# SSM table preparation: direct-term matmuls handled for two blocks per PSUM bank, an in-place complex product for the B tables, double-buffered `cl`, and rescheduled `sT`/`sB` stores

A Trainium2 kernel in Tile, reviewed for correctness before it was run.

## The reference

~~~python
import math
import jax, jax.numpy as jnp
from jax import lax
import numpy as np
D_MODEL = 1024
BATCH = 1
SEQ = 512
DEPTH = 2
N_MIXERS = 2
N_HEADS = 16
HEAD_DIM = D_MODEL // N_HEADS
Q_BLOCK = 128
SSM_GROUP = 16
N_GROUPS = D_MODEL // SSM_GROUP
STATE = 64
D_FF = ((8 * D_MODEL // 3 + 127) // 128) * 128
CONV_W = 3
N_ATTN = (DEPTH + 1) // 2
N_SSM = DEPTH // 2
EPS = 1e-6
DT_MIN = 1e-3
DT_MAX = 1e-1
kernel_name = "hybrid_stickbreak_s5_convffn_adaln"
def rms_norm(x, g):
    xf = x.astype(jnp.float32)
    y = xf * lax.rsqrt(jnp.mean(xf * xf, axis=-1, keepdims=True) + EPS)
    return (y * g.astype(jnp.float32)).astype(x.dtype)
def modulate(h, shift, scale):
    return h * (1 + scale[:, None, :]) + shift[:, None, :]
def stick_breaking_attention(h, w_qkv, w_o):
    b, s, d = h.shape
    q, k, v = jnp.split(h @ w_qkv, 3, axis=-1)
    to_heads = lambda t: t.reshape(b, s, N_HEADS, HEAD_DIM).transpose(0, 2, 1, 3)
    q, k, v = to_heads(q), to_heads(k), to_heads(v)
    kf = k.astype(jnp.float32)
    vf = v.astype(jnp.float32)
    n_blk = s // Q_BLOCK
    qb = q.reshape(b, N_HEADS, n_blk, Q_BLOCK, HEAD_DIM).transpose(2, 0, 1, 3, 4)
    key_pos = jnp.arange(s)
    scale = HEAD_DIM ** -0.5
    def block(args):
        q_blk, blk_idx = args
        q_pos = blk_idx * Q_BLOCK + jnp.arange(Q_BLOCK)
        z = jnp.einsum('bhqd,bhkd->bhqk', q_blk.astype(jnp.float32), kf) * scale
        mask = key_pos[None, :] < q_pos[:, None]
        log_beta = jax.nn.log_sigmoid(z)
        log_1mb = jnp.where(mask, jax.nn.log_sigmoid(-z), 0.0)
        suffix = lax.cumsum(log_1mb, axis=3, reverse=True) - log_1mb
        w = jnp.where(mask, jnp.exp(log_beta + suffix), 0.0)
        o = jnp.einsum('bhqk,bhkd->bhqd', w, vf)
        return o.astype(h.dtype)
    o = lax.map(block, (qb, jnp.arange(n_blk)))
    o = o.transpose(1, 0, 3, 2, 4).reshape(b, s, d)
    return o @ w_o
def s5_ssm(h, w_in, a_re, a_im, log_dt, b_re, b_im, c_re, c_im, d_skip, w_glu, b_glu, w_o):
    b, s, d = h.shape
    u = h @ w_in
    uf = u.astype(jnp.float32)
    ug = uf.reshape(b, s, N_GROUPS, SSM_GROUP)
    lam = lax.complex(a_re.astype(jnp.float32), a_im.astype(jnp.float32))
    dt = jnp.exp(log_dt.astype(jnp.float32))[:, None]
    lam_bar = jnp.exp(lam * dt)
    b_mat = lax.complex(b_re.astype(jnp.float32), b_im.astype(jnp.float32))
    b_bar = ((lam_bar - 1) / lam)[..., None] * b_mat
    bu = jnp.einsum('gph,bsgh->bsgp', b_bar, ug.astype(jnp.complex64))
    a_seq = jnp.broadcast_to(lam_bar, (1, s, N_GROUPS, STATE))
    def combine(e1, e2):
        a1, x1 = e1
        a2, x2 = e2
        return a2 * a1, a2 * x1 + x2
    _, states = lax.associative_scan(combine, (a_seq, bu), axis=1)
    c_mat = lax.complex(c_re.astype(jnp.float32), c_im.astype(jnp.float32))
    y = jnp.einsum('ghp,bsgp->bsgh', c_mat, states).real.reshape(b, s, d)
    y = (y + d_skip.astype(jnp.float32) * uf).astype(h.dtype)
    z = jax.nn.gelu(y)
    g = z * jax.nn.sigmoid(z @ w_glu + b_glu)
    return g @ w_o
def conv_ffn(h, w_up, conv_w, conv_b, w_down):
    up = h @ w_up
    up = lax.conv_general_dilated(
        up, conv_w[:, None, :], window_strides=(1,), padding=[(CONV_W - 1, 0)],
        dimension_numbers=('NWC', 'WIO', 'NWC'), feature_group_count=2 * D_FF) + conv_b
    gate, val = jnp.split(up, 2, axis=-1)
    return (jax.nn.silu(gate) * val) @ w_down
def setup_inputs(seed: int = 0) -> dict:
    key = jax.random.key(seed)
    ks = iter(jax.random.split(key, 40))
    nrm = lambda shape, std: jax.random.normal(next(ks), shape, jnp.float32) * std
    D, G, P, H, F = D_MODEL, N_GROUPS, STATE, SSM_GROUP, D_FF
    n_idx = jnp.arange(P, dtype=jnp.float32)
    inp = {}
    inp["x"] = nrm((BATCH, SEQ, D), 1.0)
    inp["c"] = nrm((BATCH, D), 1.0)
    inp["norm_mix"] = 1.0 + nrm((DEPTH, D), 0.02)
    inp["norm_ffn"] = 1.0 + nrm((DEPTH, D), 0.02)
    inp["w_mod"] = nrm((DEPTH, D, 6 * D), 0.5 * D ** -0.5)
    inp["b_mod"] = nrm((DEPTH, 6 * D), 0.02)
    inp["w_qkv"] = nrm((N_ATTN, D, 3 * D), D ** -0.5)
    inp["w_o_attn"] = nrm((N_ATTN, D, D), D ** -0.5)
    inp["w_in_ssm"] = nrm((N_SSM, D, D), D ** -0.5)
    inp["a_re"] = -0.5 + nrm((N_SSM, G, P), 0.01)
    inp["a_im"] = math.pi * n_idx + nrm((N_SSM, G, P), 0.01)
    inp["log_dt"] = jax.random.uniform(next(ks), (N_SSM, G), jnp.float32,
                                       math.log(DT_MIN), math.log(DT_MAX))
    inp["b_re"] = nrm((N_SSM, G, P, H), (2 * H) ** -0.5)
    inp["b_im"] = nrm((N_SSM, G, P, H), (2 * H) ** -0.5)
    inp["c_re"] = nrm((N_SSM, G, H, P), (2 * P) ** -0.5 * 4.0)
    inp["c_im"] = nrm((N_SSM, G, H, P), (2 * P) ** -0.5 * 4.0)
    inp["d_skip"] = nrm((N_SSM, D), 1.0)
    inp["w_glu"] = nrm((N_SSM, D, D), D ** -0.5)
    inp["b_glu"] = nrm((N_SSM, D), 0.02)
    inp["w_o_ssm"] = nrm((N_SSM, D, D), D ** -0.5)
    inp["w_up"] = nrm((DEPTH, D, 2 * F), D ** -0.5)
    inp["conv_w"] = nrm((DEPTH, CONV_W, 2 * F), CONV_W ** -0.5)
    inp["conv_b"] = nrm((DEPTH, 2 * F), 0.02)
    inp["w_down"] = nrm((DEPTH, F, D), F ** -0.5)
    inp["norm_out"] = 1.0 + nrm((D,), 0.02)
    inp["w_fin"] = nrm((D, 2 * D), 0.5 * D ** -0.5)
    inp["b_fin"] = nrm((2 * D,), 0.02)
    return inp
def reference(x, c, norm_mix, norm_ffn, w_mod, b_mod, w_qkv, w_o_attn, w_in_ssm,
              a_re, a_im, log_dt, b_re, b_im, c_re, c_im, d_skip, w_glu, b_glu, w_o_ssm,
              w_up, conv_w, conv_b, w_down, norm_out, w_fin, b_fin):
    c_act = jax.nn.silu(c)
    for i in range(DEPTH):
        mod = c_act @ w_mod[i] + b_mod[i]
        sh1, sc1, g1, sh2, sc2, g2 = jnp.split(mod, 6, axis=-1)
        h = modulate(rms_norm(x, norm_mix[i]), sh1, sc1)
        j = i // N_MIXERS
        if i % N_MIXERS == 0:
            y = stick_breaking_attention(h, w_qkv[j], w_o_attn[j])
        else:
            y = s5_ssm(h, w_in_ssm[j], a_re[j], a_im[j], log_dt[j], b_re[j], b_im[j],
                       c_re[j], c_im[j], d_skip[j], w_glu[j], b_glu[j], w_o_ssm[j])
        x = x + g1[:, None, :] * y
        h = modulate(rms_norm(x, norm_ffn[i]), sh2, sc2)
        x = x + g2[:, None, :] * conv_ffn(h, w_up[i], conv_w[i], conv_b[i], w_down[i])
    fin = c_act @ w_fin + b_fin
    sh, sc = jnp.split(fin, 2, axis=-1)
    return modulate(rms_norm(x, norm_out), sh, sc)
_drawn_inputs = setup_inputs
def setup_inputs(seed=0):
    import zlib
    import numpy as np
    out = dict(_drawn_inputs(seed))
    spreads = {}
    factors = {'norm_mix': 8.0,
     'norm_ffn': 7.087,
     'a_re': 64.0,
     'b_im': 2.688,
     'c_im': 2.677,
     'b_glu': 64.0,
     'conv_b': 7.45,
     'norm_out': 8.333,
     'b_re': 2.978,
     'c_re': 2.949,
     'b_fin': 2.902}
    for name, (base, spread) in spreads.items():
        noise = np.random.default_rng([zlib.crc32(name.encode()), seed]).standard_normal(out[name].shape)
        drawn = base * np.exp(spread * noise) if base else spread * noise
        out[name] = __import__('jax').numpy.asarray(drawn.astype(out[name].dtype))
    for name, factor in factors.items():
        out[name] = (out[name] * factor).astype(out[name].dtype)
    return out
~~~

## The kernel before

This version passed the check below.

Parts that the change does not touch are left out, as marked.

~~~python
import math
from contextlib import ExitStack, contextmanager
from itertools import count
import concourse.bass as bass
import concourse.tile as tile
from concourse import mybir
F32 = mybir.dt.float32
F32R = mybir.dt.float32r
BF16 = mybir.dt.bfloat16
I32 = mybir.dt.int32
AF = mybir.ActivationFunctionType
ALU = mybir.AluOpType
PSUM = bass.MemoryType.PSUM
DRAM = bass.MemoryType.DRAM
P = 128
T = 512
D = 1024
KD = D // P
F = 2816
NF = F // P
NH = 16
HD = 64
NG = 64
NPAIR = NG // 2
GROUPS = (8, 8, 6)
CH = 8
NC = T // CH
EPS = 1e-6
NW = 5
STATK = 0
STATN = 2
HEADK = 5
HEADS = 1
HEADW = (9, 10, 11, 12)
UPRE = 12
NACC = 6
NIDLE = (5, 2, 5)
USTG = (6, 7)
BGU = 2
PACE = 6.0
NHOLD = 2
APIN = 7
FILL = (7, 8, 13, 16)
FILL0 = (8, 10, 12, 14)
FILL7 = (6, 9, 12, 15)
TST = (0, 2, 3)
FINK = 4
FINV = (0, 2, 3, 6)
FINP = slice(0, 192), slice(192, 384)
FINT = 1
FORD = (0, 1, 2, 3, 4, 5, 7, 6)
NGLU = 5
NU = 4
NPRE = 3
KPRE = 5
NWT = 6
TAIL = 3
QK = 'kq'
BGA = 3
ZM = ((1, 0), (1, 1), (3, 0), (3, 1))
TAUX = 7
CACT = (0, 4)
_COLS = [("c0", KD), ("norm_mix", 2 * KD), ("norm_ffn", 2 * KD), ("b_mod", 96), ("norm_out", KD),
         ("b_fin", 16), ("b_glu", KD), ("conv_w", 2 * 3 * 2 * NF), ("conv_b", 2 * 2 * NF),
         ("d_skip", KD), ("log_dt", NPAIR), ("a_re", NPAIR), ("a_im", NPAIR)]
_OFF = {}
# ... lines 67 to 70 left out
NSMALL = _n
NMOD = _OFF["conv_w"]
OUT_SHAPE = (2, D * T // 2)
# ... lines 74 to 76 left out
def _trunk(ctx, tc, I, out, tap):
    nc = tc.nc
    V, S, G, PE, SP = nc.vector, nc.scalar, nc.gpsimd, nc.tensor, nc.sync
    def pool(name, bufs=1, **kw):
        return ctx.enter_context(tc.tile_pool(name=name, bufs=bufs, **kw))
# ... lines 82 to 91 left out
    def bank(p=None, name="ps"):
        p = p or mm
        return p.tile([P, 512], F32, tag="b", name=name)
    x = [xp.tile([P, T], F32, tag=f"x{k}", name=f"x{k}") for k in range(KD)]
    small = cp.tile([P, NSMALL], F32, tag="small", name="small")
    consts = cp.tile([P, 272], F32, tag="consts", name="consts")
    gctx = ExitStack()
    gvp = gctx.enter_context(tc.tile_pool(name="gemv", bufs=1, side="right"))
    cact = gvp.tile([P, D], F32, tag="cact", name="cact")
    crow = wp.tile([P, D], F32, tag="wraw", bufs=3, name="crow")[0:1, :]
    SP.dma_start(crow, I["c"])
    crows = wp.tile([P, D], F32, tag="wraw", bufs=3, name="crows")
# ... lines 104 to 108 left out
    ones = cp.tile([P, P], F32, tag="ones", name="ones")
    V.memset(ones, 1.0)
    V.memset(crows, 0.0)
    epst = cp.tile([P, 1], F32, tag="epst", name="epst")
    V.memset(epst, EPS)
    maskb = cp.tile([P, T], BF16, tag="maskb", name="maskb")
    def sm(name, i=0, n=KD):
        o = _OFF[name] + i
        return small[:, o:o + n]
# ... lines 118 to 123 left out
    def load_w(src, n=D, name="w", own=None, lined=False):
        raw = wp.tile([P, D], F32, tag="wraw", bufs=3, name=name + "_r")
# ... lines 126 to 133 left out
        if own:
            wh, wl = (own.tile([P, D], F32R, tag=name + g, name=name + g) for g in ("_h", "_l"))
        else:
            wh = wp.tile([P, D], F32R, tag="wH", bufs=NW, name=name + "_h")
            wl = wp.tile([P, D], F32R, tag="wL", bufs=NW, name=name + "_l")
# ... lines 139 to 150 left out
    def head_w(srcs, nm):
        hx = ExitStack()
        own = hx.enter_context(tc.tile_pool(name=f"hw{nm}", bufs=1, side="right", reuse_waits="tile"))
# ... lines 154 to 158 left out
    raw = cp.tile([P, 112], F32, tag="modraw", name="modraw")
    mod = cp.tile([P, 112], F32, tag="mod", name="mod")
    G.memset(raw, 0.0)
    def gemv_step(col, pinned=True, w=None, load=True, lined=False, queue=SP, hold=ExitStack):
        if w is None:
            third = pin.get("third")
            if third and next(third[1]) % 3 == 2:
                w = third[0].tile([P, D], F32, tag="wg3", bufs=1, name=f"wg{col}")
            else:
                w = gvp.tile([P, D], F32, tag="wg", bufs=2, name=f"wg{col}")
# ... lines 169 to 195 left out
    def scale_of(name, l, base):
        a = cp.tile([P, KD], F32, tag=f"A{name}{l}", name=f"A{name}{l}")
        V.scalar_tensor_tensor(a, mod[:, base:base + KD], 1.0, sm(name, l * KD), ALU.add, ALU.mult)
        return a
    HALF = (slice(0, T // 2), slice(T // 2, T))
    FULL = slice(0, T)
    def new_acc():
        return np_.tile([P, T], F32, tag="acc", bufs=1, name="acc")
    def acc_sq(acc, k, cr=FULL):
        if k == 0:
            S.activation(acc[:, cr], x[0][:, cr], AF.Square)
        else:
            sq = np_.tile([P, T], F32, tag="sq", bufs=2, name="sq")
            pin["sq"] = S.activation(sq[:, cr], x[k][:, cr], AF.Square)
            V.tensor_tensor(acc[:, cr], acc[:, cr], sq[:, cr], ALU.add)
    def rstd_new(acc):
        dg = np_.tile([P, T], F32, tag="dg", bufs=1, name="dg")
        return dict(acc=acc, ps=bank(aux, "stat"), dg=dg, bc=dg)
    def sqrt_table():
        warm = np_.tile([P, 64], F32, tag="warm", bufs=1, name="warm")[:, 0:1]
        tc.keep_in_program_order(S.activation(warm, ones[:, 0:1], AF.Abs_reciprocal_sqrt))
    def rstd_y(R, cr, pinned=False, more=(), between=lambda: None, ahead=False, w=1):
# ... lines 218 to 227 left out
        v, y, t = (np_.tile([P, 4 * w], F32, tag=g, bufs=2, name=g)[:, :t1 - t0] for g, w in (("nv", 1), ("ny", 4), ("ntm", 1)))
# ... lines 229 to 234 left out
    def rstd_stat(R, cr, pinned=False):
# ... lines 236 to 239 left out
        t = np_.tile([P, T], F32, tag="sq", bufs=2, name="ntw")[:, :cr.stop - cr.start]
# ... lines 241 to 244 left out
    def new_h():
        hh = [hp_.tile([P, T], F32R, tag=f"hH{k}", name=f"hH{k}") for k in range(KD)]
        hl = [hp_.tile([P, T], F32R, tag=f"hL{k}", name=f"hL{k}") for k in range(KD)]
# ... lines 248 to 250 left out
    def norm_tile(h, k, bc, a, b, cr=FULL, pinned=False, first=None, mid=None):
        n = cr.stop - cr.start
        t = np_.tile([P, T], F32, tag="nt1", bufs=2, name="nt1")[:, :n]
        u = np_.tile([P, T], F32, tag="nt2", bufs=1, name="nt2")[:, :n]
# ... lines 255 to 304 left out
    def out_proj(wsrc, rhs, gcol, acc2, nm, tail=TAIL, perm=False, n=D, after=lambda: None, part=(), last=None, head=None, getw=None, step=lambda: None, early={}):
# ... lines 306 to 308 left out
        getw = getw or (lambda mt: early[mt] if mt in early else load_w(wsrc(mt), n=n, name=f"{nm}{mt}"))
        def cols(ap, cr):
            return half_cols(ap, cr) if perm and cr != FULL else ap[:, cr]
        def run(ps, w, cr, mid={}, k0=0, pinned=False):
# ... lines 313 to 341 left out
        R = rstd_new(acc2)
# ... lines 343 to 360 left out
    def ffn(l, R, prep=None, last=None, hook=lambda: None):
# ... lines 362 to 365 left out
        with ExitStack() as fc:
            fp = fc.enter_context(tc.tile_pool(name=f"ffn{l}", bufs=1, reuse_waits="tile"))
# ... lines 368 to 382 left out
            def conv(i, s, ps):
                mt = s * NF + i
                ca = fp.tile([P, T], F32, tag=f"ca{s}", bufs=2, name=f"ca{s}")
# ... lines 386 to 392 left out
            def unit_out(i, j, pss, nxt=lambda: None):
                cg = conv(i, 0, pss[0])
                nxt()
                m = bank(aux if i < 2 else mm, "gm") if prep else fp.tile([P, T], F32, tag="gm", bufs=1, name="gm")
# ... lines 397 to 401 left out
                gh = fp.tile([P, T], F32R, tag=f"gH{j}", name=f"gH{i}")
                gl = fp.tile([P, T], F32R, tag=f"gL{j}", name=f"gL{i}")
# ... lines 404 to 415 left out
            for gi, gn in enumerate(GROUPS):
# ... lines 417 to 420 left out
                if gi == 0:
# ... lines 422 to 430 left out
                    warm = np_.tile([P, 64], F32, tag="warm", bufs=1, name="warms")[:, 0:1]
# ... lines 432 to 466 left out
    def attention(acc, sq7):
        with ExitStack() as av_, ExitStack() as ac:
            vp = av_.enter_context(tc.tile_pool(name="attnv", bufs=1, reuse_waits="tile"))
            otile = lambda i, nm: vp.tile([P, T], F32, tag=f"o{i}", name=nm)
            wgs = vp.tile([P, 4, D], F32, tag="vn", name="wgs")
# ... lines 472 to 478 left out
            a = cp.tile([P, KD], F32, tag="Amix0", name="Amix0")
            def loads(k):
                for v in (1, 0):
                    wload(v, k)
                raw = wp.tile([P, D], F32, tag="wraw", bufs=3, name=f"wv{k}_r")
# ... lines 484 to 486 left out
            def high(k):
                w = [wp.tile([P, D], F32R, tag=f"w{g.upper()}", bufs=NW, name=f"wv{k}_{g}") for g in "hl"]
# ... lines 489 to 508 left out
            R = rstd_new(acc)
            R["bc"] = {0: bank(aux, "rbc"), T // 2: bank(name="rbc")}
            rb = np_.tile([P, T], F32, tag="sq", bufs=2, name="rb")
            raw0 = wp.tile([P, D], F32, tag="wraw", bufs=3, name="wv0_r")
# ... lines 513 to 515 left out
            wv0 = [wp.tile([P, D], F32R, tag=f"w{g.upper()}", bufs=NW, name=f"wv0_{g}") for g in "hl"]
# ... lines 517 to 538 left out
            nt = np_.tile([P, T], F32, tag="nt1", bufs=2, name="nt1_0")
            af = np_.tile([P, T], F32, tag="nt2", bufs=1, name="nt2_0")
# ... lines 541 to 556 left out
            HI, LO = ((0, 0), (0, 1)), ((1, 0),)
# ... lines 558 to 606 left out
            vn = vp.tile([P, 4, D], F32, tag="vn", name="vn")
# ... lines 608 to 615 left out
            warm = np_.tile([P, 64], F32, tag="warm", bufs=1, name="warm")[:, 0:1]
            pe_pin(S.activation(warm, ones[:, 0:1], AF.Sigmoid))
            ap = ac.enter_context(tc.tile_pool(name="attn", bufs=1, reuse_waits="tile"))
            pin["third"] = ap, count()
            kz = [[ap.tile([P, T], F32R, tag=f"kz{b}{h2}", name=f"kz{b}{h2}") for h2 in range(2)] for b in range(2)]
# ... lines 621 to 645 left out
            def proj(pr, todo=None):
# ... lines 647 to 656 left out
                def evict(s, ps):
                    lo, hi = slice(0, HD), slice(HD, P)
                    if s:
                        kl = kz[pr % 2]
                        st = [ap.tile([P, T], F32R, tag=g, bufs=2, name=f"{g}{pr}") for g in ("kA", "kB")]
                    else:
                        st = [np_.tile([P, T], F32, tag=g, bufs=2, name=f"q_{g}{pr}").bitcast(F32R) for g in ("sq", "nt1")]
# ... lines 664 to 675 left out
            def z_row(pr, i, order=free):
# ... lines 677 to 688 left out
                for h2 in range(2):
                    om = ap.tile([P, n], F32, tag=f"om{i}", bufs=2, name="om")
# ... lines 691 to 694 left out
            def t_grp(pr, gi, order=free):
                js = ((0,), (1,), (2, 3))[gi]
                for h2 in range(2):
# ... lines 698 to 703 left out
                    t = ap.tile([P, T], F32, tag="wT", bufs=NWT, name="wT")
# ... lines 705 to 707 left out
            def av(pr, js, order=free):
                if 0 in js:
                    po[pr] = bank(name=f"o{pr}")
                for j in js:
                    for h2 in range(2):
                        src = wT[pr, h2, min(j, 2)]
                        src = src[:, 256:384] if j == 3 else src[:, :T - j * P]
                        hd = (2 * pr + h2) * HD
                        pe_pin(PE.matmul(po[pr][h2 * HD:(h2 + 1) * HD, j * P:], vn[:, j, hd:hd + HD], src, start=j == 0, stop=j == 3))
                if 3 in js and pr >= 6:
                    S.activation(oh[pr], po[pr], AF.Copy)
                    V.tensor_tensor(ol[pr], po[pr], oh[pr].bitcast(F32), ALU.subtract)
                elif 3 in js:
                    o = otile(pr, f"oT{pr}")
                    order("S", lambda: S.activation(o, po[pr], AF.Copy))
                    tap(f"o{pr}", o)
                    oT[pr] = o
            def window(pr, units, fill=FILL, hooks={}):
                n, done = len(units), 0
                pv = pr - 1
                for st, share in enumerate(fill):
# ... lines 729 to 800 left out
            def o_tiles(k):
                oh[k], ol[k] = (hp_.tile([P, T], F32R, tag=f"h{g}{k}", name=f"o{g}{k}") for g in "HL")
            def o_split(k, order=follow):
                o_tiles(k)
                order("S", lambda: S.activation(oh[k], oT[k], AF.Copy))
                order("V", lambda: V.tensor_tensor(ol[k], oT[k], oh[k].bitcast(F32), ALU.subtract))
            def out_w(mt):
                part.append([load_w(wsrc(mt), name=f"wo{mt}", lined=True), None])
            def out_w2():
                out_w(1)
# ... lines 811 to 814 left out
            def wo_unit(mt, k):
                if not k:
                    part[mt][1] = bank(name=f"wo{mt}")
                if oh[k] is None:
                    o_split(k)
# ... lines 820 to 832 left out
            R = out_proj(wsrc, list(zip(oh, ol)), mcol(0, 2, 0), acc2, "wo", part=[(w, ps, 7) for w, ps in part], early=early,
                         head=([up_src(0, q, s) for q in range(2) for s in range(2)], "upo"))
        return R
    sB = dram.tile([8, P, 2, 512], F32, tag="sB", name="sB")
    sC = dram.tile([8, P, 8, P], F32, tag="sC", name="sC")
    sT = dram.tile([8, P, 8, P], F32, tag="sT", name="sT")
    sR = dram.tile([8, P, 2, 256], F32, tag="sR", name="sR")
    sL = dram.tile([2, 8, NPAIR * P], F32, tag="sL", name="sL")
    decay = cp.tile([P, NPAIR], F32, tag="decay", name="decay")
    def ssm_prep(fc):
        pp = fc.enter_context(tc.tile_pool(name="prep", bufs=1, reuse_waits="tile"))
        E = G
        def cmul(orr, oi, ar, ai, br, bi, t1, t2, e=E):
            e.tensor_tensor(t1, ar, br, ALU.mult)
            e.tensor_tensor(t2, ai, bi, ALU.mult)
            e.tensor_tensor(orr, t1, t2, ALU.subtract)
            e.tensor_tensor(t1, ar, bi, ALU.mult)
            e.tensor_tensor(t2, ai, br, ALU.mult)
            e.tensor_tensor(oi, t1, t2, ALU.add)
        def bcast(ap, n):
            return ap.rearrange("p (q o) -> p q o", o=1).to_broadcast([P, ap.shape[1], n])
        def gen():
            pw = pp.tile([P, 2, 9, NPAIR], F32, tag="pw", name="pw")
            npi = pp.tile([P, 9, NPAIR], F32, tag="npi", name="npi")
            fr, fi = (pp.tile([P, NPAIR], F32, tag=g, name=g) for g in ("fr", "fi"))
            tc1 = ExitStack()
            pt_ = tc1.enter_context(tc.tile_pool(name="prept", bufs=1, reuse_waits="tile"))
            def v32(tag, n=NPAIR, dt=F32):
                return pt_.tile([P, n], dt, tag=tag, name=tag)
            def expo(dst, src):
                xx, k, r, p = (v32(f"e{q}") for q in range(4))
                ki = v32("eki", dt=I32)
                MAGIC = 12582912.0
                V.tensor_scalar(xx, src, -87.0, 88.0, ALU.max, ALU.min)
                V.tensor_scalar(k, xx, 1.4426950408889634, MAGIC, ALU.mult, ALU.add)
                V.tensor_scalar(k, k, MAGIC, None, ALU.subtract)
                V.scalar_tensor_tensor(r, k, -0.693145751953125, xx, ALU.mult, ALU.add)
                V.scalar_tensor_tensor(r, k, -1.4286068203094173e-06, r, ALU.mult, ALU.add)
                cs = [1 / 5040, 1 / 720, 1 / 120, 1 / 24, 1 / 6, 0.5, 1.0]
                V.tensor_scalar(p, r, cs[0], None, ALU.mult)
                for c in cs[1:]:
                    V.scalar_tensor_tensor(p, p, c, r, ALU.add, ALU.mult)
                V.tensor_scalar(k, k, 8388608.0, 127.0 * 8388608.0, ALU.mult, ALU.add)
                V.tensor_copy(ki, k)
                V.scalar_tensor_tensor(dst, p, 1.0, ki.bitcast(F32), ALU.add, ALU.mult)
            are, aim = sm("a_re", 0, NPAIR), sm("a_im", 0, NPAIR)
            dt, mag, ph = v32("dt"), v32("mag"), v32("ph")
            expo(dt, sm("log_dt", 0, NPAIR))
            V.tensor_tensor(ph, are, dt, ALU.mult)
            expo(mag, ph)
# ... lines 883 to 885 left out
            NA = 9
            an, k, co, si = (pt_.tile([P, NA, NPAIR], F32, tag=g, name=g) for g in ("an", "sk", "co", "si"))
            for q in range(NA):
                V.tensor_scalar(an[:, q, :], ph, float(1 << q), None, ALU.mult)
            MAGIC = 12582912.0
            V.tensor_scalar(k, an, 0.15915494309189535, MAGIC, ALU.mult, ALU.add)
            V.tensor_scalar(k, k, MAGIC, None, ALU.subtract)
            for c in (-6.28125, -0.0019350051879882812, -3.019916050561233e-07):
                V.scalar_tensor_tensor(an, k, c, an, ALU.mult, ALU.add)
# ... lines 895 to 901 left out
            for q in range(4):
                for ri, u in enumerate((co, si)):
                    V.tensor_tensor(pw[:, ri, 1 << q, :], mag, u[:, q, :], ALU.mult)
                if q < 3:
                    V.tensor_tensor(mag, mag, mag, ALU.mult)
            V.tensor_copy(decay, mag)
            tmp, tmp2 = (pt_.tile([P, 3, NPAIR], F32, tag=g, name=g) for g in ("c1", "c2"))
            for n, base in ((1, 2), (3, 4)):
                m0, m1 = (pw[:, ri, base:base + 1, :].to_broadcast([P, n, NPAIR]) for ri in range(2))
                cmul(pw[:, 0, base + 1:base + 1 + n, :], pw[:, 1, base + 1:base + 1 + n, :], pw[:, 0, 1:1 + n, :], pw[:, 1, 1:1 + n, :], m0, m1, tmp[:, :n, :], tmp2[:, :n, :])
            E.tensor_scalar(npi, pw[:, 1], -1.0, 0.0, ALU.mult, ALU.add)
            den, lr, t1, t2 = v32("den"), v32("lr"), v32("ft1"), v32("ft2")
            V.tensor_scalar(lr, pw[:, 0, 1, :], 1.0, None, ALU.subtract)
            li = pw[:, 1, 1, :]
            V.tensor_tensor(t1, are, are, ALU.mult)
            V.tensor_tensor(t2, aim, aim, ALU.mult)
            V.tensor_tensor(den, t1, t2, ALU.add)
            V.reciprocal(den, den)
            V.tensor_tensor(t1, lr, are, ALU.mult)
            V.tensor_tensor(t2, li, aim, ALU.mult)
            V.tensor_tensor(fr, t1, t2, ALU.add)
            V.tensor_tensor(fr, fr, den, ALU.mult)
            V.tensor_tensor(t1, li, are, ALU.mult)
            V.tensor_tensor(t2, lr, aim, ALU.mult)
            V.tensor_tensor(fi, t1, t2, ALU.subtract)
            V.tensor_tensor(fi, fi, den, ALU.mult)
            yield
            yield
            lf = pt_.tile([P, 2, 8, NPAIR], F32, tag="lf", name="lf")
            lt1, lt2 = (pt_.tile([P, 8, NPAIR], F32, tag=g, name=g) for g in ("lt1", "lt2"))
            f0, f1 = (f.rearrange("p (o q) -> p o q", o=1).to_broadcast([P, 8, NPAIR]) for f in (fr, fi))
            cmul(lf[:, 0, ::-1, :], lf[:, 1, ::-1, :], pw[:, 0, :8, :], pw[:, 1, :8, :], f0, f1, lt1, lt2)
            yield
            yield
            def lf_out():
                pt = bank(aux, "ptl")
                for m in range(4):
                    pe_pin(PE.transpose(pt[:, m * P:(m + 1) * P], lf[:, m // 2, m % 2 * 4:m % 2 * 4 + 4, :].rearrange("p a q -> p (a q)"), ident))
                lt = pt_.tile([P, 4, P], F32, tag="lt", name="lt")
                S.activation(lt.rearrange("p m n -> p (m n)"), pt, AF.Copy)
                SP.dma_start(sL.rearrange("r (s a) (q n) -> (a q) (r s) n", s=2, n=P), lt)
            HP = NPAIR // 2
            for hb in range(2):
                ps_ = slice(hb * HP, (hb + 1) * HP)
                tb = pt_.tile([P, 2, HP, NC], F32, tag="tb", name="tb")
                tt = pt_.tile([P, 2, HP, 32], F32, tag="tt", name="tt")
                E.memset(tb[:, 0, :, 0:1], 1.0)
                E.memset(tb[:, 1, :, 0:1], 0.0)
                for q in range(6):
                    n = 1 << q
                    e0, e1 = bcast(co[:, 3 + q, ps_], n), bcast(si[:, 3 + q, ps_], n)
                    cmul(tb[:, 0, :, n:2 * n], tb[:, 1, :, n:2 * n], tb[:, 0, :, :n], tb[:, 1, :, :n], e0, e1, tt[:, 0, :, :n], tt[:, 1, :, :n])
                    if q > 3:
                        yield
                        yield
                    if hb == 0 and q == 4:
                        lf_out()
                for ri in range(2):
                    G.dma_start(sR[hb * 4:(hb + 1) * 4, :, ri, :].rearrange("b p n -> p b n"), tb[:, ri].rearrange("p (b q) c -> p b (q c)", b=4))
            tc1.close()
            tc2 = ExitStack()
            pb = tc2.enter_context(tc.tile_pool(name="prepb", bufs=1, reuse_waits="tile"))
            kza = pb.tile([P, 2, 112 + P], F32, tag="kz", name="kz")
            bda = pb.tile([P, 2, 2, 4, 32], F32, tag="bd", name="bd")
            E.memset(kza[:, :, :112], 0.0)
            E.memset(bda, 0.0)
            t1 = pb.tile([P, 4 * 144], F32, tag="t1", name="t1")
            t2 = pb.tile([P, 4 * 144], F32, tag="t2", name="t2")
            bb = pb.tile([P, 2, NPAIR, 16], F32, tag="bb", name="bb")
            ball = pb.tile([P, 2, NPAIR, 16], F32, tag="bl", name="ball")
            for ri in range(2):
                G.dma_start(ball[:, ri].rearrange("p a b -> p (a b)"), I[("b_re", "b_im")[ri]])
            def v3(t):
                return t[:, :512].rearrange("p (q o) -> p q o", o=16)
            cmul(bb[:, 0], bb[:, 1], ball[:, 0], ball[:, 1], bcast(fr, 16), bcast(fi, 16), v3(t1), v3(t2))
            yield
            yield
            yield
            def direct(bi, bd, cl):
                pk = bank(aux, f"pk{bi}")
                for ri in range(2):
                    for q in range(4):
                        pe_pin(PE.matmul(pk[q * 32:(q + 1) * 32, :P], bd[:, ri, q, :], cl[:, ri, q, 0:8, :].rearrange("p a h -> p (a h)"), start=ri == 0, stop=ri == 1))
                kz = kza[:, bi % 2, :]
                S.activation(kz[:, 112:], pk[:, :P], AF.Copy)
                V.scalar_tensor_tensor(kz[:, 112:128], delta, sm("d_skip", bi, 1), kz[:, 112:128], ALU.mult, ALU.add)
            def t_out(bi, js):
                kz = kza[:, bi % 2, :]
                for j in js:
                    held(sT[bi].rearrange("(h j) g c -> j g h c", j=8)[j], kz[:, 112 - 16 * j:240 - 16 * j])
            def held(out, in_):
                tc.keep_in_program_order(SP.dma_start(out, in_))
            def load_bl(bi):
                put = held if bi else G.dma_start
                lam = pb.tile([P, 2, 512], F32, tag="lam", name="lam")
                bt = pb.tile([P, 2, 512], F32, tag="bt", name="bt")
                cs = slice(bi * 512, (bi + 1) * 512)
                for ri in range(2):
                    put(lam[:, ri, :], sL[ri, :, cs].rearrange("(o j) x -> o j x", o=1).to_broadcast([16, 8, 512]))
                    put(bt[:, ri, :], I[("b_reT", "b_imT")[ri]][:, cs].rearrange("h (o x) -> h o x", o=1).to_broadcast([16, 8, 512]))
                return lam, bt
            def cl_out(bi, cl):
                for ri in range(2):
                    for g2 in range(2):
                        held(sC[bi, ri * 64:ri * 64 + 64].rearrange("n (q g) c -> g n q c", g=2)[g2],
                             cl[g2 * 64:g2 * 64 + 64, ri, :, 1:, :].rearrange("n q a h -> n q (a h)"))
            owe = None
            nxt = load_bl(0)
            for bi in range(8):
                qs = slice(bi * 4, bi * 4 + 4)
                bl = pb.tile([P, 2, 512], F32, tag="bl", name="bl")
                lam, bt = nxt
                cmul(bl[:, 0], bl[:, 1], lam[:, 0], lam[:, 1], bt[:, 0], bt[:, 1], t1[:, :512], t2[:, :512])
                yield
                if owe:
                    cl_out(bi - 1, owe[2])
                    direct(*owe)
                bc = pb.tile([P, 2, 4, 16], F32, tag="bc", name="bc")
                for ri in range(2):
                    held(bc[:, ri].rearrange("p a b -> p (a b)"), I[("c_re", "c_im")[ri]][:, bi * 64:(bi + 1) * 64])
                yield
                cl = pb.tile([P, 2, 4, 9, 16], F32, tag="cl", name="cl")
                def v4(t):
                    return t[:, :4 * 144].rearrange("p (q a h) -> p q a h", q=4, a=9)
                def cpv(ap):
                    v = ap[:, :, qs].rearrange("p a q -> p q a")
                    return v.rearrange("p q (a o) -> p q a o", o=1).to_broadcast([P, 4, 9, 16])
                def cv(ri):
                    return bc[:, ri].rearrange("p q (o h) -> p q o h", o=1).to_broadcast([P, 4, 9, 16])
                E.tensor_tensor(v4(t1), cv(0), cpv(pw[:, 0]), ALU.mult)
                E.tensor_tensor(v4(t2), cv(1), cpv(npi), ALU.mult)
                E.tensor_tensor(cl[:, 0], v4(t1), v4(t2), ALU.add)
                E.tensor_tensor(v4(t1), cv(0), cpv(npi), ALU.mult)
                E.tensor_tensor(v4(t2), cv(1), cpv(pw[:, 0]), ALU.mult)
                E.tensor_tensor(cl[:, 1], v4(t1), v4(t2), ALU.subtract)
                bd = bda[:, bi % 2]
                for g2 in range(2):
                    rr = slice(g2 * 64, g2 * 64 + 64)
                    E.tensor_copy(bd[rr, :, :, g2 * 16:g2 * 16 + 16], bb[rr, :, qs, :])
                if owe:
                    t_out(bi - 1, range(4))
                owe = bi, bd, cl
                yield
                held(sB[bi].rearrange("p r n -> p (r n)"), bl.rearrange("p r n -> p (r n)"))
                if bi < 7:
                    nxt = load_bl(bi + 1)
                if bi:
                    t_out(bi - 1, range(4, 8))
                yield
            cl_out(7, owe[2])
            direct(*owe)
            t_out(7, range(8))
            tc2.close()
        g = gen()
# ... lines 1056 to 1063 left out
    sU = dram.tile([8, CH, P, NC], F32, tag="sU", name="sU")
    sV = dram.tile([T + 1, D], F32, tag="sV", name="sV")
    def ssm(R):
# ... lines 1067 to 1069 left out
        with ExitStack() as zc:
            zp = zc.enter_context(tc.tile_pool(name="ssz", bufs=1, reuse_waits="tile"))
            zf = [zp.tile([P, T], F32, tag=f"z{k}", name=f"z{k}") for k in range(KD)]
            blk = [dict() for _ in range(8)]
            with ExitStack() as sc:
                tp = sc.enter_context(tc.tile_pool(name="sst", bufs=1, reuse_waits="tile"))
                def load_scan(bi):
                    d = blk[bi]
                    d["B"] = tp.tile([P, 2, 512], F32, tag="pB", bufs=2, name="pB")
                    d["R"] = tp.tile([P, 2, 256], F32, tag="pR", bufs=2, name="pR")
                    for g, src in (("B", sB), ("R", sR)):
                        follow("P", lambda: SP.dma_start(d[g].rearrange("p r n -> p (r n)"), src[bi].rearrange("p r n -> p (r n)")))
                def load_out(bi):
                    d = blk[bi]
                    d["T"] = tp.tile([P, 8, P], F32, tag="pT", bufs=2, name="pT")
                    d["C"] = tp.tile([P, 8, P], F32, tag="pC", bufs=2, name="pC")
# ... lines 1086 to 1091 left out
                hx, ws = pin["hw"]
                hd = [(ws[bi], bank(name=f"u{bi}")) for bi in range(4)]
                head_mm(R, h, a, b, hd)
                hx.close()
                sp = sc.enter_context(tc.tile_pool(name="ssm", bufs=1, reuse_waits="tile"))
                dense = []
                def run(n):
                    for q in range(min(n, len(dense))):
                        dense.pop(0)()
                def mm(*q, **kw):
                    pe_pin(PE.matmul(*q, **kw))
                def u_out(bi, ps):
                    d = blk[bi]
                    ut = sp.tile([P, CH, NC], F32, tag="ut", bufs=2, name="ut")
                    S.activation(ut, ps.rearrange("p (c j) -> p j c", j=CH), AF.Copy)
                    (S if bi < 4 else G).dma_start(sU[bi].rearrange("j p c -> p j c"), ut)
                    u = d["u"] = sp.tile([P, 8, NC], F32, tag="u", bufs=NU, name="u")
# ... lines 1109 to 1113 left out
                rhos = [sp.tile([P, 4, NC], F32, tag=f"rho{q}", name=f"rho{q}") for q in range(2)]
                sts = [sp.tile([P, 8, NC], F32, tag=f"st{q}", name=f"st{q}") for q in range(2)]
# ... lines 1116 to 1118 left out
                def st_scan(bi):
                    d = blk[bi]
                    u = d["u"]
                    rho = rhos[bi % 2]
                    S.activation(rho[:, :, 1:], decay[:, bi * 4:bi * 4 + 4].rearrange("p (q o) -> p q o", o=1).to_broadcast([P, 4, NC - 1]), AF.Copy)
                    pv = bank(aux, name=f"pv{bi}")
                    for q in range(4):
                        for ri in range(2):
                            for g2 in range(2):
                                mm(pv[g2 * 64:g2 * 64 + 64, ri * 256 + q * 64:ri * 256 + q * 64 + 64],
                                   d["B"][:, ri, q * P + g2 * 64:q * P + g2 * 64 + 64], u[:, 2 * q + g2, :], start=True, stop=True)
                    R = d["R"]
                    v2 = pv.rearrange("p (r n) -> p r n", r=2)
                    cosb, sinb = (R[:, q:q + 1, :].to_broadcast([P, 2, 256]) for q in range(2))
                    rho = rho.rearrange("p q c -> p (q c)")
                    def tmp(tag, bufs=1):
                        return sp.tile([P, 2, 256], F32, tag=tag, bufs=bufs, name=tag)
                    m1, m2, vr = tmp("m1", 2), tmp("m2"), tmp("vr")
                    V.tensor_tensor(m1, v2, cosb, ALU.mult)
                    V.tensor_tensor(m2, v2[:, ::-1, :], sinb, ALU.mult)
                    for ri in range(2):
                        V.tensor_tensor(m1[:, ri], m1[:, ri], m2[:, ri], (ALU.add, ALU.subtract)[ri])
                        V.tensor_tensor_scan(vr[:, ri], rho, m1[:, ri], 0.0, ALU.mult, ALU.add)
                    s1, s2 = tmp("m1", 2), tmp("m2")
                    V.tensor_tensor(s1, vr, cosb, ALU.mult)
                    V.tensor_tensor(s2, vr[:, ::-1, :], sinb, ALU.mult)
                    for ri in range(2):
                        pin["comb"] = V.tensor_tensor(s1[:, ri], s1[:, ri], s2[:, ri], (ALU.subtract, ALU.add)[ri])
                    d["s1"] = s1
                    if not bi:
                        st_state(bi)
                def st_state(bi, pins=()):
# ... lines 1151 to 1153 left out
                    with behind_head(pins):
                        for ri in range(2):
                            for g2 in range(2):
                                S.activation(st[ri * 64:ri * 64 + 64].rearrange("p (q g) c -> p q g c", g=2)[:, :, g2, 1:],
                                             s1[g2 * 64:g2 * 64 + 64, ri].rearrange("p (q c) -> p q c", q=4)[:, :, :NC - 1], AF.Copy)
                def st_out(bi):
                    d = blk[bi]
                    u, st = d["u"], d["st"]
                    py = bank(aux, name=f"py{bi}")
                    for src, tab in ((u, "T"), (st, "C")):
                        for q in range(4):
# ... lines 1165 to 1167 left out
                    yn = d["yn"] = sp.tile([P, 8, 4, 16], F32, tag="yn", bufs=2, name="yn")
                    ins = S.activation(yn.rearrange("p i q h -> p q i h"), py.rearrange("p (q i h) -> p q i h", q=4, i=8), AF.Copy)
                    if bi < 7:
                        st_state(bi + 1, [ins])
                def st_tr(bi):
                    yn = blk[bi]["yn"]
                    for i in range(4):
                        pe_pin(PE.transpose(pz[:, i * P:(i + 1) * P], yn[:, 2 * i:2 * i + 2].rearrange("p i q h -> p (i q h)"), ident))
                    for i in range(2):
                        for g2 in range(2):
# ... lines 1178 to 1180 left out
                def u_units(bi):
                    with behind_head(pin["head"][HEADW[bi - 4]]):
                        w = load_w(I["w_in"][bi * P:(bi + 1) * P, :], name=f"win{bi}")
                    ps = bank(name=f"u{bi}")
                    def unit(k):
                        mm3(ps, wk(w, k), (h[0][k], h[1][k]), k == 0, k == KD - 1, True)
# ... lines 1187 to 1189 left out
                def glu_units(k):
                    with behind_head([u_loads]):
                        w = load_w(I["w_gluk"][k * P:(k + 1) * P, :], n=NGLU * P, name=f"wglk{k}")
                    S.activation(zh[0][k], zf[k], AF.Copy)
                    pin["low"] = V.tensor_tensor(zh[1][k], zf[k], zh[0][k].bitcast(F32), ALU.subtract)
                    dense.extend(lambda mt=mt: mm3(gb[mt], wk(w, mt), (zh[0][k], zh[1][k]), k == 0, k == KD - 1, True) for mt in range(NGLU))
# ... lines 1196 to 1235 left out
            gp = zc.enter_context(tc.tile_pool(name="ssg", bufs=1, reuse_waits="tile"))
            gz = []
            for mt in range(KD):
# ... lines 1239 to 1245 left out
                sg = gp.tile([P, T], F32, tag="sg", bufs=2, name="sgl")
                S.activation(sg, ps, AF.Sigmoid, bias=sm("b_glu", mt, 1))
                V.tensor_tensor(zf[mt], sg, zf[mt], ALU.mult)
                gh = gp.tile([P, T], F32R, tag=f"gzH{mt}", name=f"gzH{mt}")
                gl = gp.tile([P, T], F32R, tag=f"gzL{mt}", name=f"gzL{mt}")
# ... lines 1251 to 1256 left out
            R = out_proj(lambda mt: I["w_os"][mt * P:(mt + 1) * P, :], gz, mcol(1, 2, 0), acc2, "wos", perm=True, after=lambda: bg(min(1, sum(q[0] is not None for q in bgq) - 24)),
# ... lines 1258 to 1260 left out
    warm0 = np_.tile([P, 64], F32, tag="warm", bufs=1, name="warm")[:, 0:1]
# ... lines 1262 to 1275 left out
    for k in range(KD):
        sq = acc if k == 0 else np_.tile([P, T], F32, tag=("sq", "nt1")[k % 2], bufs=2, name="sq")
# ... lines 1278 to 1284 left out
    R = attention(acc, sq)
    for k in range(KD):
        tap(f"x1_{k}", x[k])
    R = ffn(0, R, prep=ssm_prep)
    for k in range(KD):
        tap(f"x2_{k}", x[k])
    R = ssm(R)
# ... lines 1292 to 1294 left out
    H = T // 2
    out_t = out[0].rearrange("(d t) -> d t", t=H)
    out_n = out[1].rearrange("(t d) -> t d", d=D)
    with ExitStack() as fctx:
        F_ = {}
        def hook():
            bg(1000)
            gctx.close()
            op = F_["op"] = fctx.enter_context(tc.tile_pool(name="fin", bufs=1, side="right", reuse_waits="tile"))
            F_["a"] = scale_of("norm_out", 0, mcol(2, 1, 0))
            sF = dram.tile([D], F32, tag="sF", name="sF")
            SP.dma_start(sF.rearrange("(k p) -> p k", p=P), b)
            F_["brow"] = op.tile([P, D], F32, tag="brow", name="brow")
            SP.dma_start(F_["brow"], sF.rearrange("(o d) -> o d", o=1).to_broadcast([P, D]))
        ca, cb = HALF
        def last(R):
            op, a, brow = F_["op"], F_["a"], F_["brow"]
            bcs, bci = R["bc"][:, ca], R["y"]
            sq = op.tile([P, T], F32, tag="sq", name="sq7")
            sqi = V.tensor_tensor(sq[:, cb], x[KD - 1][:, cb], x[KD - 1][:, cb], ALU.mult)
            xa = [op.tile([P, H], F32, tag=f"xa{k}", name=f"xa{k}") for k in range(KD)]
# ... lines 1316 to 1325 left out
            o2 = [op.tile([P, 2, H], F32, tag=f"o2{q}", name="fo") for q in range(4)]
            for q, k in enumerate(FORD):
                t = op.tile([P, H], F32, tag="t", bufs=4, name="ft")
# ... lines 1329 to 1336 left out
            on = [op.tile([P, 512], F32, tag="on", bufs=4, name="fn") for q in range(4)]
            def scaled(cs):
                S.activation(on[0][:, cs], pt[0][:, cs], AF.Copy, scale=y[:, 0:1])
                G.tensor_tensor(on[0][:, cs], on[0][:, cs], brow[:, cs], ALU.add)
            def fused(q, cs):
                tt, c = divmod(q, 2)
                pe_pin(V.scalar_tensor_tensor(on[q][:, cs], pt[q][:, cs], y[:, tt:tt + 1], brow[:, c * 512 + cs.start:c * 512 + cs.stop], ALU.mult, ALU.add))
            def store(q, cs, eng=SP):
                tt, c = divmod(q, 2)
                eng.dma_start(out_n[tt * P:(tt + 1) * P, c * 512 + cs.start:c * 512 + cs.stop], on[q][:, cs])
# ... lines 1347 to 1420 left out
def kernel(**inputs):
# ... lines 1422 to 1425 left out
    aps = {k: nc.dram_tensor(f"in_{k}_dram", arrays[f"in_{k}_dram"].shape, F32, kind="ExternalInput").ap()
           for k in (n[3:-5] for n in arrays)}
    out = nc.dram_tensor("out_0_dram", OUT_SHAPE, F32, kind="ExternalOutput").ap()
# ... lines 1429 to 1433 left out
~~~

## The change

The preparation generator runs on GpSimd under the first FFN and builds the per-block SSM tables. The change evaluates the direct term for two blocks in one PSUM bank, which cuts the bank turnovers and groups the PE work. To hold two `cl` tiles at once it drops the separate `bl` tile, forms the B product in place in `lam`, and lends a `cl` slot to `ball`. The `sT` stores are drained from a small queue, so they are spread over the following steps.

~~~diff
--- before.py
+++ after.py
@@ -848,8 +848,15 @@
             e.tensor_tensor(orr, t1, t2, ALU.subtract)
             e.tensor_tensor(t1, ar, bi, ALU.mult)
             e.tensor_tensor(t2, ai, br, ALU.mult)
             e.tensor_tensor(oi, t1, t2, ALU.add)
+        def cmul_in(ar, ai, br, bi, t1, t2, e=E):
+            e.tensor_tensor(t1, ai, br, ALU.mult)
+            e.tensor_tensor(t2, ai, bi, ALU.mult)
+            e.tensor_tensor(br, ar, br, ALU.mult)
+            e.tensor_tensor(bi, ar, bi, ALU.mult)
+            e.tensor_tensor(ar, br, t2, ALU.subtract)
+            e.tensor_tensor(ai, bi, t1, ALU.add)
         def bcast(ap, n):
             return ap.rearrange("p (q o) -> p q o", o=1).to_broadcast([P, ap.shape[1], n])
         def gen():
             pw = pp.tile([P, 2, 9, NPAIR], F32, tag="pw", name="pw")
@@ -967,25 +974,28 @@
             E.memset(bda, 0.0)
             t1 = pb.tile([P, 4 * 144], F32, tag="t1", name="t1")
             t2 = pb.tile([P, 4 * 144], F32, tag="t2", name="t2")
             bb = pb.tile([P, 2, NPAIR, 16], F32, tag="bb", name="bb")
-            ball = pb.tile([P, 2, NPAIR, 16], F32, tag="bl", name="ball")
+            ball = pb.tile([P, 2 * 4 * 9 * 16], F32, tag="cl", bufs=2, name="ball")[:, :2 * NPAIR * 16].rearrange("p (r q h) -> p r q h", r=2, q=NPAIR)
             for ri in range(2):
                 G.dma_start(ball[:, ri].rearrange("p a b -> p (a b)"), I[("b_re", "b_im")[ri]])
             def v3(t):
                 return t[:, :512].rearrange("p (q o) -> p q o", o=16)
             cmul(bb[:, 0], bb[:, 1], ball[:, 0], ball[:, 1], bcast(fr, 16), bcast(fi, 16), v3(t1), v3(t2))
             yield
             yield
             yield
-            def direct(bi, bd, cl):
-                pk = bank(aux, f"pk{bi}")
-                for ri in range(2):
+            def direct(blocks):
+                pk = bank(aux, f"pk{blocks[0][0]}")
+                cols = [slice(n * P, (n + 1) * P) for n in range(len(blocks))]
+                for (bi, bd, cl), cs in zip(blocks, cols):
                     for q in range(4):
-                        pe_pin(PE.matmul(pk[q * 32:(q + 1) * 32, :P], bd[:, ri, q, :], cl[:, ri, q, 0:8, :].rearrange("p a h -> p (a h)"), start=ri == 0, stop=ri == 1))
-                kz = kza[:, bi % 2, :]
-                S.activation(kz[:, 112:], pk[:, :P], AF.Copy)
-                V.scalar_tensor_tensor(kz[:, 112:128], delta, sm("d_skip", bi, 1), kz[:, 112:128], ALU.mult, ALU.add)
+                        for ri in range(2):
+                            pe_pin(PE.matmul(pk[q * 32:(q + 1) * 32, cs], bd[:, ri, q, :], cl[:, ri, q, 0:8, :].rearrange("p a h -> p (a h)"), start=ri == 0, stop=ri == 1))
+                for (bi, bd, cl), cs in zip(blocks, cols):
+                    kz = kza[:, bi % 2, :]
+                    S.activation(kz[:, 112:], pk[:, cs], AF.Copy)
+                    V.scalar_tensor_tensor(kz[:, 112:128], delta, sm("d_skip", bi, 1), kz[:, 112:128], ALU.mult, ALU.add)
             def t_out(bi, js):
                 kz = kza[:, bi % 2, :]
                 for j in js:
                     held(sT[bi].rearrange("(h j) g c -> j g h c", j=8)[j], kz[:, 112 - 16 * j:240 - 16 * j])
@@ -1004,24 +1014,34 @@
                 for ri in range(2):
                     for g2 in range(2):
                         held(sC[bi, ri * 64:ri * 64 + 64].rearrange("n (q g) c -> g n q c", g=2)[g2],
                              cl[g2 * 64:g2 * 64 + 64, ri, :, 1:, :].rearrange("n q a h -> n q (a h)"))
-            owe = None
+            owe, ts = [], []
             nxt = load_bl(0)
+            def t_next():
+                if ts:
+                    t_out(*ts.pop(0))
             for bi in range(8):
                 qs = slice(bi * 4, bi * 4 + 4)
-                bl = pb.tile([P, 2, 512], F32, tag="bl", name="bl")
                 lam, bt = nxt
-                cmul(bl[:, 0], bl[:, 1], lam[:, 0], lam[:, 1], bt[:, 0], bt[:, 1], t1[:, :512], t2[:, :512])
+                cmul_in(lam[:, 0], lam[:, 1], bt[:, 0], bt[:, 1], t1[:, :512], t2[:, :512])
+                if bi == 7:
+                    t_next()
                 yield
-                if owe:
-                    cl_out(bi - 1, owe[2])
-                    direct(*owe)
+                if bi == 7:
+                    t_next()
+                if bi:
+                    cl_out(bi - 1, owe[-1][2])
+                if len(owe) > 1 or bi == 7:
+                    direct(owe)
+                    for q, _, _ in owe:
+                        ts += [(q, range(4)), (q, range(4, 8))]
+                    owe = []
                 bc = pb.tile([P, 2, 4, 16], F32, tag="bc", name="bc")
                 for ri in range(2):
                     held(bc[:, ri].rearrange("p a b -> p (a b)"), I[("c_re", "c_im")[ri]][:, bi * 64:(bi + 1) * 64])
                 yield
-                cl = pb.tile([P, 2, 4, 9, 16], F32, tag="cl", name="cl")
+                cl = pb.tile([P, 2 * 4 * 9 * 16], F32, tag="cl", bufs=2, name="cl").rearrange("p (r q a h) -> p r q a h", r=2, q=4, a=9)
                 def v4(t):
                     return t[:, :4 * 144].rearrange("p (q a h) -> p q a h", q=4, a=9)
                 def cpv(ap):
                     v = ap[:, :, qs].rearrange("p a q -> p q a")
@@ -1037,20 +1057,18 @@
                 bd = bda[:, bi % 2]
                 for g2 in range(2):
                     rr = slice(g2 * 64, g2 * 64 + 64)
                     E.tensor_copy(bd[rr, :, :, g2 * 16:g2 * 16 + 16], bb[rr, :, qs, :])
-                if owe:
-                    t_out(bi - 1, range(4))
-                owe = bi, bd, cl
+                held(sB[bi].rearrange("p r n -> p (r n)"), lam.rearrange("p r n -> p (r n)"))
+                t_next()
+                owe.append((bi, bd, cl))
                 yield
-                held(sB[bi].rearrange("p r n -> p (r n)"), bl.rearrange("p r n -> p (r n)"))
+                t_next()
                 if bi < 7:
                     nxt = load_bl(bi + 1)
-                if bi:
-                    t_out(bi - 1, range(4, 8))
                 yield
-            cl_out(7, owe[2])
-            direct(*owe)
+            cl_out(7, owe[0][2])
+            direct(owe)
             t_out(7, range(8))
             tc2.close()
         g = gen()
         def step():
~~~

## The check

The check is the build for the chip, then a run in the instruction-level simulator with its race detector on. The run must end, and the outputs must be finite and agree with the reference within bounds. The ways it can end:

A. it passes
B. a data race: two accesses to the same memory (SBUF, PSUM or DRAM) that nothing orders, a PSUM bank conflict among them
C. a semaphore race: a wait that different increments can meet, or an increment or clear that is not ordered with a wait and can change what the wait sees
D. deadlock or hang: instructions wait on each other for ever, whether the build finds the cycle, the simulator stops, or the run times out
E. NaN or inf turns up in an output or on the way
F. wrong values: finite, but they differ from the reference by more than the check allows
G. a read of memory that was never written or still holds another tile's data, or an access out of bounds
H. the build refuses the kernel: no space, an operand or instruction that the hardware rules do not allow, or a check of the builder such as low-precision accumulation
I. the chip stops the program with an error

## The review, before the run

**Queue and trip counts.** `owe` holds block 0 after trip 0 and blocks 0 and 1 after trip 1. Trip 2 runs `direct([0,1])`, trip 4 `[2,3]`, trip 6 `[4,5]`, trip 7 `[6]`, and the tail `[7]`.
- `cl_out(bi - 1, owe[-1][2])` sees the previous block in every trip. In trip 2 it sees block 1, and in trip 7 block 6.
- `ts` gains four entries in trips 2, 4 and 6. Trips 2–5 pop two each and trip 6 pops two.
- Trip 7 pops 5a and 5b before `direct([6])`, then 6a and 6b. The tail does all of block 7. Every `sT` slice is stored once.
- There are still four yields per trip, so the generator's pacing does not change.

**`kza`, two halves.** `direct([2,3])` rewrites both halves in trip 4, and the last store of block 1 was issued in trip 3. `direct([6])` rewrites half 0, and 4b was issued in trip 6. `direct([7])` rewrites half 1, and 5b was issued before `direct([6])`. Every reader precedes the next writer in program order, so Tile orders the pairs.

**`bda`.** Block 2 overwrites half 0 after `direct([0,1])` in the same trip, and block 3 overwrites half 1 one trip later. Blocks 6 and 7 follow the read of 4 and 5 in trip 6. Safe.

**`cl`, two slots.** The order of first writes is `ball`, cl0, cl1, cl2 and so on. cl1 needs the release of `ball`, whose last reader is the `bb` product. cl2 needs cl0, whose last readers are `cl_out(0)` and `direct([0,1])`, both emitted earlier in trip 2. cl4 and cl6 repeat this, and cl7 needs cl5, which was read in trip 6. All slot waits point backwards, so no cycle forms. `ball` uses 1024 of 1152 elements and reads only those; `cl` writes all 1152.

**`lam`, `bt`.** `cmul_in` takes both products with `ai` before it overwrites `br` and `bi`. Then `ar = ar*br - ai*bi` and `ai = ar*bi + ai*br`, which is correct. Outputs alias inputs with identical patterns, so each element is read before it is replaced. The `sB` store is emitted before `load_bl(bi + 1)` claims the single `lam` slot, so the reload waits for that DMA.

**PSUM.** Two blocks take columns 0–127 and 128–255 of one bank. The Trainium skill's PSUM page says a start clears the written bits of the whole bank on the quadrants written, while the data stay. `ri` is now the inner loop, so each start/stop pair closes before the next start in that quadrant. Block 1's start therefore cannot spoil an unfinished sum of block 0. The `st_scan` code already uses several starts in one bank.

ScalarE reads block 0's columns only after all 16 matmuls, because Tile orders accesses by bank within a tile. That closes the bank-conflict suspicion.

**SBUF space, the least trusted place.** Removing `bl` frees 4096 bytes and the second `cl` adds 4608, a net of +512 bytes per partition. The `prepb` pool goes from 30080 to 30592.
- With `pp` (3712) and the visible FFN tiles (40960), the FFN phase adds 75264 bytes over the permanent pools.
- The unchanged SSM phase adds 16384 + 28672 + 30720 = 75776 over the same pools, with `gemv` still open, and it built before.
- The new peak therefore stays below one already accepted, as far as the visible allocations show.

**Views.** `cl` is now a flat tile rearranged to five dimensions with the same strides, so `cl[:, ri, q, 0:8, :]` and the `cl_out` slices address as before. Slicing after `rearrange` already appears in `st_state`.

**Numerics.** The products and the two-term accumulations keep their values. Only the order of the terms in one commutative add differs.

**Deadlock.** Held SP transfers, pinned PE matmuls and Pool work all wait on earlier program points. The later `lam` reload costs time only.

Chances: A 88%, B 2%, C 1%, D 3%, E 1%, F 2%, G 1%, H 2%, I 0%.

Forecast: A

## The result

The version passed the check.

## An earlier try

An earlier version of this change produced NaN or inf:

~~~text
NonfiniteError: sT_114 has 131072 nan elements, 100%
~~~

From that version to this one:

~~~diff
--- before.py
+++ after.py
@@ -1018,21 +1018,23 @@
             owe, ts = [], []
             nxt = load_bl(0)
             def t_next():
                 if ts:
                     t_out(*ts.pop(0))
             for bi in range(8):
                 qs = slice(bi * 4, bi * 4 + 4)
                 lam, bt = nxt
                 cmul_in(lam[:, 0], lam[:, 1], bt[:, 0], bt[:, 1], t1[:, :512], t2[:, :512])
-                if len(ts) > 2:
+                if bi == 7:
                     t_next()
                 yield
+                if bi == 7:
+                    t_next()
                 if bi:
                     cl_out(bi - 1, owe[-1][2])
                 if len(owe) > 1 or bi == 7:
                     direct(owe)
                     for q, _, _ in owe:
                         ts += [(q, range(4)), (q, range(4, 8))]
                     owe = []
                 bc = pb.tile([P, 2, 4, 16], F32, tag="bc", name="bc")
                 for ri in range(2):
~~~

## Which parts matter

Each of these was run through the same check:

- the change without its part at lines 971 to 971 (from `ball = pb.tile([P, 2, NPAIR, 16], F32, tag="bl", name="ball")`) of the kernel before: was refused by the build ("ValueError: Not enough space for pool "prepb" with 33.875 kb per partition, max_allocated=0 in MemoryType.SB. There was 31.53125 kb per partition left /   Pool allocated at kernel.py:970 /   line 1448, in kernel: trunk(tc, aps, out)")
- the change without its part at lines 1023 to 1023 (from `cl = pb.tile([P, 2, 4, 9, 16], F32, tag="cl", name="cl")`) of the kernel before: was refused by the build ("AssertionError: In a pool, same tags must have the same bufs, align_bytes and offset, but bufs 1 != 2 or align_bytes 32 != 32 or offset None != None for cl /   line 452, in ffn: pace(11.0) /   line 414, in pace: step()")

## Why

**Every `sT` block is stored.** Entries enter `ts` only for blocks 0 to 6, two each, so 14 in all. Trips 2 to 7 each pop two at the unconditional `t_next()` calls, which makes 12. The two `if bi == 7:` pops bring this to 14, and `t_out(7, range(8))` in the tail covers block 7.

The earlier try decides this place. It had `if len(ts) > 2: t_next()` instead of the two pops.
- At the start of trips 3 to 7 the queue holds 2, 0, 2, 0 and 2 entries, so that condition is never true.
- Only 12 entries were popped. Trip 7 popped block 5's pair, and block 6's pair stayed in the list when the loop ended.
- The message reports 131072 NaN elements, 100%. One `sT` block is 128 × 8 × 128 = 131072 elements. The message does not name the block; the count of pops gives block 6.

**The `kza` halves.** `direct` writes the half `bi % 2`. Block 5's stores come before `direct([7])`, and the stores of blocks 0 to 4 come before the `direct` of the blocks two later. Tile keeps a write behind earlier reads in the code.

**Space.** The `prepb` tiles sum to 30592 bytes, or 29.875 kb: `cl` 9216, `bb`, `lam` and `bt` 4096 each, `t1` and `t2` 2304 each, `bda` 2048, `kza` 1920, `bc` 512.
- With `ball` kept under tag `bl` the build asked for 33.875 kb, exactly 4 kb more, and had 31.53125 kb.
- So `ball` cannot keep a slot of its own beside two `cl` slots; with a `cl` slot lent to it, 1.65625 kb stays free at that pool.

**The two `cl` slots.** `direct([0,1])` reads cl0 and cl1. cl1 can take the slot of `ball`, last read by the `cmul` into `bb`. cl2 can take cl0's slot; the readers of cl0, `cl_out(0)` in trip 1 and `direct([0,1])` earlier in trip 2, precede cl2's first write.

The run with the old `cl` line was refused only because `ball` and `cl` shared a tag with `bufs` 2 and 1. It does not show what one slot would do. By the code, cl1's write in trip 1 would wait for cl0's release, and the last holder is `direct([0,1])` later, in trip 2.

**One PSUM bank for two blocks.** Blocks take columns 0–127 and 128–255. The Trainium skill's page "PSUM — Partial Sum Buffer" says a start clears the written bits of the whole bank on the quadrants written and leaves the data. The block loop is outermost, so both `ri` terms of block 0 are finished before block 1 starts. With the block loop inside `ri`, block 1's start would clear block 0's bits, and block 0's second term would overwrite its first (not run).

**In-place product.** `cmul_in` forms both products with `ai` in `t1` and `t2` before writing `br` and `bi`, and writes `ar` and `ai` last. Overwriting `br` before `t1` is formed would give wrong B tables (not run).

**The `lam` slot.** The `sB` store of `lam` is held on SP before `load_bl(bi + 1)`. If the load came first, its held SP write would wait for the release of the old `lam`, while the store that reads it stood behind it in SP order: a cycle (not run).

No run isolates the matmul order, the in-place product or the place of the `sB` store. For these the explanation rests on the code and the passing run.

## On a chip

The pass says nothing about whether the pairing of blocks makes the kernel faster, since no timing is shown. The sharing of one bank by two finished groups rests on the skill page on PSUM, which gives the clearing rule as measured on trn2 and says a mistake there raises no error; no chip run of this kernel is shown.

## The review in hindsight

The forecast was right. The deciding step was the trip-by-trip count of `ts`, ending in "Trip 7 pops 5a and 5b before `direct([6])`, then 6a and 6b". That is the very place where the earlier try left a block unstored.

Its space figure of 30592 bytes is confirmed by the refused build: 33.875 kb less the 4 kb of `bl` is 29.875 kb. Its comparison with the SSM phase gave a margin of 512 bytes; the tool shows 1.65625 kb free at that pool, so the conclusion stood.

Two statements are slightly off, with no effect on the result. "both emitted earlier in trip 2" is wrong for `cl_out(0)`: `cl_out(bi - 1, ...)` emits it in trip 1. "Only the order of the terms in one commutative add differs" is also wrong. `cmul` forms `ar*bi + ai*br`, and `cmul_in` adds `bi` (now `ar*bi`) and `t1` (`ai*br`) in the same order.

The PSUM paragraph credits the inner `ri` loop, and its reason holds. The outermost block loop alone already keeps each block's sum closed before the next block starts.

## What to carry to other kernels

When stores are moved into a queue drained by a loop, count entries pushed against entries popped over every trip, the last one and the tail included; a conditional pop can have a condition that is never true, and a DRAM block then stays unwritten. When a buffer is doubled, sum the pool in bytes and check every tile that shares the tag, since all must have the same `bufs`. When several accumulation groups share a PSUM bank and quadrant, see that each is complete before the next start.
